# A change to a kernel

A Trainium2 kernel in raw Bass. Each change is traced through the code before it is run; then its result is given, and at the end why.

## The inputs

From the reference program:

~~~python
D_MODEL = 1024
BATCH = 1
SEQ = 512
DEPTH = 2
HEAD_DIM = 64
QBLOCK = 128
N_A = 8
N_B = 8
N_B_KV = 2
WINDOW = 128
N_C = 8
N_IDX = 8
D_IDX = 32
TOPK_MAX = 256
N_D = 8
Q_LORA = 256
KV_LORA = 128
QK_NOPE = 64
QK_ROPE = 32
V_DIM = 64
ROPE_THETA = 10000.0
REL_BUCKETS = 32
REL_MAX_EXACT = 16
REL_MAX_DIST = 128
REL_SLOTS = N_B + N_C
D_FF = 4 * D_MODEL
EPS = 1e-6
EVEN_SIZES = (N_A * HEAD_DIM, N_A * HEAD_DIM, N_A * HEAD_DIM, N_A,
              N_B * HEAD_DIM, N_B_KV * HEAD_DIM, N_B_KV * HEAD_DIM)
EVEN_IN = sum(EVEN_SIZES)
EVEN_OUT = N_A * HEAD_DIM + N_B * HEAD_DIM
ODD_SIZES = (N_C * HEAD_DIM, HEAD_DIM, HEAD_DIM,
             N_IDX * D_IDX, D_IDX, N_IDX,
             Q_LORA, KV_LORA, QK_ROPE)
ODD_IN = sum(ODD_SIZES)
ODD_OUT = N_C * HEAD_DIM + N_D * V_DIM
kernel_name = "hybrid_fox_swa_dsa_mla_trunk"
_drawn_inputs = setup_inputs
def setup_inputs(seed: int = 0) -> dict:
    key = jax.random.key(seed)
    ks = jax.random.split(key, 20)
    NE = (DEPTH + 1) // 2
    NO = DEPTH // 2
    f32 = jnp.float32
    def nrm(k, shape, fan_in):
        return jax.random.normal(k, shape, f32) * (fan_in ** -0.5)
    def gain(k, shape):
        return 1.0 + 0.02 * jax.random.normal(k, shape, f32)
    return {
        "x": jax.random.normal(ks[0], (BATCH, SEQ, D_MODEL), f32),
        "norm_mix_e": gain(ks[1], (NE, D_MODEL)),
        "w_in_e": nrm(ks[2], (NE, D_MODEL, EVEN_IN), D_MODEL),
        "b_forget": 2.0 + 0.5 * jax.random.normal(ks[3], (NE, N_A), f32),
        "sink_logits": 0.5 * jax.random.normal(ks[4], (NE, N_B), f32),
        "w_out_e": nrm(ks[5], (NE, EVEN_OUT, D_MODEL), EVEN_OUT),
        "norm_mix_o": gain(ks[6], (NO, D_MODEL)),
        "w_in_o": nrm(ks[7], (NO, D_MODEL, ODD_IN), D_MODEL),
        "norm_cq": gain(ks[8], (NO, Q_LORA)),
        "norm_ckv": gain(ks[9], (NO, KV_LORA)),
        "w_uq": nrm(ks[10], (NO, Q_LORA, N_D * (QK_NOPE + QK_ROPE)), Q_LORA),
        "w_ukv": nrm(ks[11], (NO, KV_LORA, N_D * (QK_NOPE + V_DIM)), KV_LORA),
        "w_out_o": nrm(ks[12], (NO, ODD_OUT, D_MODEL), ODD_OUT),
        "norm_mlp": gain(ks[13], (DEPTH, D_MODEL)),
        "w_mlp1": nrm(ks[14], (DEPTH, D_MODEL, D_FF), D_MODEL),
        "w_mlp2": nrm(ks[15], (DEPTH, D_FF, D_MODEL), D_FF),
        "rel_bias": 0.5 * jax.random.normal(ks[16], (REL_BUCKETS, REL_SLOTS), f32),
        "norm_final": gain(ks[17], (D_MODEL,)),
    }
def setup_inputs(seed=0):
    import zlib
    import numpy as np
    out = dict(_drawn_inputs(seed))
    spreads = {}
    factors = {'norm_mix_e': 4.436,
     'sink_logits': 8.0,
     'norm_mix_o': 5.97,
     'norm_cq': 8.0,
     'norm_ckv': 8.0,
     'norm_final': 2.868}
    for name, (base, spread) in spreads.items():
        noise = np.random.default_rng([zlib.crc32(name.encode()), seed]).standard_normal(out[name].shape)
        drawn = base * np.exp(spread * noise) if base else spread * noise
        out[name] = __import__('jax').numpy.asarray(drawn.astype(out[name].dtype))
    for name, factor in factors.items():
        out[name] = (out[name] * factor).astype(out[name].dtype)
    return out
~~~

## The kernel

This version passes the check below. Parts that the changes do not touch are left out, as marked.

~~~python
from contextlib import ExitStack
import numpy as np
import concourse.bass as bass
from concourse import mybir
F32 = mybir.dt.float32
F32R = mybir.dt.float32r
BF16 = mybir.dt.bfloat16
ALU = mybir.AluOpType
ACT = mybir.ActivationFunctionType
AX = mybir.AxisListType
P = 128
D = 1024
KT = D // P
S = 512
NQ = S // P
# ... lines 16 to 20 left out
HD = 64
NH = 8
W = 128
# ... lines 24 to 31 stand in the diff
EVEN_IN, ODD_IN = 2312, 1352
C_LEN, B_LEN = S + P - 1, 2 * W + P - 1
N_GATE = 2 + 2 * NH
def shape_constants():
# ... lines 36 to 58 left out
    rope = np.zeros((P, S), np.float32)
# ... lines 60 to 64 left out
    return {"c_onehot": onehot, "c_fixed": np.ascontiguousarray(fixed), "c_rope": rope}
N_SETUP = 5 + 64 // NH
# ... lines 67 to 73 stand in the diff
        return [(f"ka{i}", 512 + P * i), (f"qa{i}", P * i), (f"va{i}", 1024 + P * i)]
    even = pair(0)[:1] + [("fa", 1536)] + pair(0)[1:] + pair(1) + pair(2)[:2] + pair(3)[:1] + pair(2)[2:] + pair(3)[1:2] \
        + [("kb", 2056)] + pair(3)[2:] + [("qb0", 1544), ("vb", 2184)] + [(f"qb{i}", 1544 + P * i) for i in range(1, 4)]
    odd = [("nar", 896), ("qi0", 640), ("qi1", 768), ("cq0", 936), ("cq1", 1064), ("ckv", 1192), ("kv", 512)] \
        + [(f"qc{i}", P * i) for i in range(4)]
    return even, odd
EVEN, ODD = slab_plan()
# ... lines 81 to 86 left out
OUT_TILES_AT = {10: ((0, 0, 1),), 11: ((0, 1, 2),), 12: ((0, 2, 3),), 13: ((0, 3, 4),), 14: ((0, 4, 6),), 15: ((1, 0, 3),)}
# ... lines 88 to 95 stand in the diff
N_MLP0 = N_OUT0 + KT
N_IN1 = N_MLP0 + 2 * KT * GROUPS
N_OUT1 = N_IN1 + len(ODD)
N_MLP1 = N_OUT1 + KT
# ... lines 100 to 104 left out
def trunk(nc, x, norm_mix_e, w_in_e, b_forget, sink_logits, w_out_e, norm_mix_o, w_in_o, norm_cq, norm_ckv,
          w_uq, w_ukv, w_out_o, norm_mlp, w_mlp1, w_mlp2, rel_bias, norm_final,
          c_onehot, c_fixed, c_rope, out):
    with ExitStack() as ctx:
        def sb(name, shape, dt=F32):
            return ctx.enter_context(nc.sbuf_tensor(name, shape, dt))
        def sem(name):
            return ctx.enter_context(nc.semaphore(name))
        bank = [ctx.enter_context(nc.psum_tensor(f"bank{i}", [P, 512], F32)) for i in range(8)]
        bias_rows = nc.dram_tensor("bias_rows", (2 * NH, 1024), F32, kind="Internal").ap()
        flip_r = sb("flip_r", [P, P], F32R)
        ones = sb("ones", [P, P])
# ... lines 117 to 130 left out
        rstd_q = sb("rstd_q", [P, S])
        rstd_k = sb("rstd_k", [P, S])
        sqsum = sb("sqsum", [P, S])
        sq = sb("sq", [P, 2, S])
        tbuf = sb("tbuf", [P, 2, S])
        strip_raw = sb("strip_raw", [P, 2, S])
        strip_h = sb("strip_h", [P, 2, S], F32R)
        strip_l = sb("strip_l", [P, 2, S], F32R)
        rope = sb("rope", [P, S])
        probs = sb("probs", [P, 2, 1280])
        probT_h = sb("probT_h", [P, 1280], F32R)
        probT_l = sb("probT_l", [P, 1280], F32R)
# ... lines 143 to 182 left out
        vd = tiles(NQ, 2 * NH * HD)
# ... lines 184 to 186 left out
        cq = (tiles(2), tiles(2))
        ckv = (take(S), take(S))
        kc = (take(S), take(S))
# ... lines 190 to 193 left out
        kr = [[kd[a][HD * (1 - e):HD * (2 - e), e, :] for e in range(2)] for a in range(2)]
        rstd_odd = mask_c[:, 0:2 * S].bitcast(F32)
# ... lines 196 to 205 left out
        qc_raw = [rope[:, :], strip_raw[:, 0, :], strip_raw[:, 1, :], rstd[:, :]]
        diag = [sqsum, sq[:, 1, :]]
        onehot = strip_raw[0:BUCKETS + 1, :, :].rearrange("p a b -> p (a b)")
        bias_out = strip_raw[0:2 * NH, :, :].rearrange("p a b -> p (a b)")
# ... lines 210 to 216 stand in the diff
        setup_loaded = sem("setup_loaded")
# ... lines 218 to 228 left out
        w_lo = sem("w_lo")
        slab_done = sem("slab_done")
        slab_taken = sem("slab_taken")
        p_hi = sem("p_hi")
# ... lines 233 to 236 left out
        sq_ready = sem("sq_ready")
# ... lines 238 to 243 left out
        norm_ready = sem("norm_ready")
# ... lines 245 to 263 left out
        pt_lo = sem("pt_lo")
        o_ready = sem("o_ready")
        o_hi = sem("o_hi")
        o_pair_lo = sem("o_pair_lo")
        o_half = sem("o_half")
        o_sum = sem("o_sum")
# ... lines 270 to 282 left out
        relu_ready = sem("relu_ready")
# ... lines 284 to 289 stand in the diff
        mask_ready = sem("mask_ready")
# ... lines 291 to 301 left out
        odd_ready = sem("odd_ready")
# ... lines 303 to 307 left out
        kr_hi = sem("kr_hi")
        kr_ready = sem("kr_ready")
# ... lines 310 to 351 left out
        def attention(j):
            return "ABDC"[j // NH]
        def pt_parts(j):
            if attention(j) == "B":
                return [(0, 3, 0, 0, 256), (1, 3, 256, 128, 256), (2, 5, 0, 256, 256), (3, 5, 256, 384, 128)]
            if attention(j) == "A":
                return [(0, 3, 0, 0, 512), (1, 5, 0, 128, 384), (3, 5, 384, 384, 128), (2, 3, 0, 256, 256)]
            return [(0, 3, 0, 0, 512), (1, 4, 0, 128, 384), (3, 4, 384, 384, 128), (2, 5, 0, 256, 256)]
# ... lines 360 to 365 left out
        def pt_bank_of(j, i):
            banks = [b for _, b, _, _, _ in pt_parts(j)]
            return sum(1 for k in range(i) if banks[k + 1] != banks[k])
        def pt_before(j):
            return sum(len(pt_banks(i)) for i in range(j))
# ... lines 371 to 397 left out
        def v_rank(name):
            return [e[0] for e in EVEN if e[0][0] == "v"].index(name)
        def v_tile(name):
            return vb if name == "vb" else pairs[int(name[2]) % 2]["v"]
# ... lines 402 to 407 stand in the diff
            return sum(1 for i in range(j) if attention(i) in "BC")
        def prep_rank(j):
            return sum(1 for i in range(j) if attention(i) in "ABC")
        def out_bank(j):
            if j < 2 * NH:
                return bank[6]
            return bank[7] if attention(j) == "D" or j % 2 else bank[6]
# ... lines 415 to 422 left out
        def head_steps(first, last):
            return range(first - 4, last)
# ... lines 425 to 533 left out
        def _(pe):
            mm = nc.tensor.matmul
            def product(dst, lhs, rhs, start=True, stop=True, check=True):
# ... lines 537 to 543 stand in the diff
                    if tile_wait:
                        tile_wait(k)
                    cols = slice(width * k, width * (k + 1))
                    last = product(dst, (wh[:, slot, cols], wl[:, slot, cols]), (acts[0][:, k, :], acts[1][:, k, :]),
                                   start=k == 0, stop=k == KT - 1)
                    if k == KT - 1:
# ... lines 550 to 555 stand in the diff
                for k in ks:
                    cols = slice(P * k, P * (k + 1))
                    w = weights(n)
                    last = product(pj(n)[:, :], (w[0][:, cols], w[1][:, cols]), (act(0, k), act(1, k)),
                                   start=k == whole[0], stop=k == whole[-1])
# ... lines 561 to 573 stand in the diff
                mm(bank[0][:, :], ones[:, :], sq[:, 0, :], start=True, stop=True).then_inc(spread_done, 1)
            def turn_values(n, b):
                pe.wait_ge(slab_taken, n + 1)
# ... lines 577 to 580 left out
            def mlp_group(n0, H0, norm, g):
                base = n0 + 16 * g
                for s in range(2 * KT):
                    n = base + s
                    pe.wait_ge(slab_taken, n - 3)
                    if s < KT:
                        wait = (lambda k: pe.wait_ge(xg_lo, XG_BEFORE[norm] + k + 1)) if s == 0 else None
                        part = {0: lambda: sum_squares(norm), 1: lambda: spread(norm)}.get(s) if isinstance(g, int) else None
                        slab(n, (n0 + s) % 2, pj(n0 + s)[:, :], xn, wait, norm_part=part, after=4 - s)
                    else:
                        wait = (lambda k: pe.wait_ge(h_lo, 8 * g + (H0 + k + 1))) if s == KT else None
                        slab(n, (n0 + s) % 2, pj(n0 + s)[:, :], hid, wait)
# ... lines 593 to 596 left out
            def scores(j):
# ... lines 598 to 603 stand in the diff
                    pe.wait_ge(dq_lo, h + 1)
# ... lines 605 to 610 left out
                if j == 2 * NH:
                    pe.wait_ge(dv_lo, 4)
                    pe.wait_ge(dk_taken, 1)
                    pe.wait_ge(kr_ready, 1)
                for i, (blk, b, col, width, _) in enumerate(units(j)):
# ... lines 616 to 620 left out
                    if kind == "B":
                        t = h // 2
                        kv = h // 4
# ... lines 624 to 668 left out
            def turn_probs(j, parts_of=lambda kind: range(4)):
# ... lines 670 to 680 left out
                for i in parts_of(attention(j)):
                    kt, b, col, q0, nq = parts[i]
                    if i == 0 or parts[i - 1][1] != b:
                        bank_left(j, pt_bank_of(j, i))
                    for q in range(q0, q0 + nq, P):
                        blk = q // P
                        _, _, _, width, pcol = unit_of(j, blk)
# ... lines 688 to 698 left out
            def values_of(j, dst, stationary, check=True):
                for i, (kt, b, col, q0, nq) in enumerate(pt_parts(j)):
                    pe.wait_ge(pt_lo, pt_before(j) + pt_bank_of(j, i) + 1)
                    pc = 512 * pt_bank_of(j, i) + col
                    out_q = dst[:, q0:q0 + nq]
                    mm(out_q, stationary(kt), probT_h[:, pc:pc + nq], start=i == 0, stop=False, skip_group_check=not check)
                    last = mm(out_q, stationary(kt), probT_l[:, pc:pc + nq], start=False, stop=i == 3,
                              skip_group_check=not check)
                last.then_inc(o_ready, 1)
            def values(j):
# ... lines 709 to 721 stand in the diff
                if j:
                    pe.wait_ge(o_sum, j)
                tile = v_tile(EVEN[head_slabs(j)[1]][0])
                e = (j % NH) // 4 if attention(j) == "B" else j % 2
                values_of(j, out_bank(j), lambda kt: tile[:, kt, P * e:P * (e + 1)], attention(j) != "B")
            def latent_query(h):
                if h == 0:
                    pe.wait_ge(p_lo, SPLIT0 + 4)
                    pe.wait_ge(low_lo, N_LOW)
# ... lines 731 to 737 stand in the diff
                    last = product(query_bank(h)[:, :],
                                   (wuq[0][:, k, P * h:P * (h + 1)], wuq[1][:, k, P * h:P * (h + 1)]),
                                   (cq[0][:, k, :], cq[1][:, k, :]), start=k == 0, stop=k == 1)
                last.then_inc(dq_ready, 1)
            def latent_keys(t):
                if t == 0:
                    pe.wait_ge(norm_ready, NORMS.index("ckv") + 1)
                else:
                    pe.wait_ge(dq_taken, 2 * t + 1)
                product(key_bank(t)[:, :], (wuk[0][:, P * t:P * (t + 1)], wuk[1][:, P * t:P * (t + 1)]),
                        ckv).then_inc(dk_ready, 1)
            def heads(first, last, steps):
                for s in steps:
                    if first <= s + 2 < last:
                        scores(s + 2)
                    if latent(first, s + 4):
                        latent_query((s + 4) % NH)
                    if first <= s:
                        values(s)
                    if first <= s + 1 < last:
                        turn_probs(s + 1)
                    if latent(first, s + 4) and s % 2 == 0:
                        latent_keys((s + 4) % NH // 2)
            def first_slab(n, norm_part=None, after=KT - 1):
# ... lines 762 to 766 left out
                slab(n, n % 2, pj(n)[0:rows, :], (xh, xl), (lambda k: pe.wait_ge(xg_lo, k + 1)) if n == 0 else None,
                     width=rows, norm_part=norm_part, after=after)
# ... lines 769 to 853 left out
            for n in range(N_OUT0 + 3, N_OUT0 + KT):
                if n >= N_OUT0 + 4:
                    pe.wait_ge(slab_taken, n - 3)
                else:
# ... lines 858 to 872 stand in the diff
                                           ident[0:8, 0:8])
            last.then_inc(wi_turned, 1)
            for i in range(N_IDX):
# ... lines 876 to 882 left out
                for blk in (1, 2, 3):
# ... lines 884 to 886 left out
                    qs = slice(P * blk, P * (blk + 1))
# ... lines 888 to 899 stand in the diff
# ... lines 900 to 902 left out
# ... lines 903 to 921 stand in the diff
            pe.wait_ge(slab_taken, N_END)
            sum_squares("final")
# ... lines 924 to 934 left out
        def _(act):
            def copy(dst, src, scale=1.0):
                return nc.scalar.activation(dst, src, ACT.Copy, scale=scale)
            def split(slot, loaded, free):
                act.wait_ge(raw_loaded[slot], loaded)
                if free is not None:
                    act.wait_ge(slab_done, free)
                copy(wh[:, slot, :], raw[:, slot, :]).then_inc(w_hi, 1)
# ... lines 943 to 946 left out
            def split_slab(n):
                if n < N_END:
                    split(n % 2, raw_count(n), n - 1 if n >= 2 else None)
# ... lines 950 to 952 left out
            def f32(ap):
                return ap.bitcast(F32)
# ... lines 955 to 966 left out
            def root(norm):
                act.wait_ge(rec_ready, NORMS.index(norm) + 1)
                nc.scalar.activation(fin[:, 2, :], fin[:, 1, :], ACT.Sqrt).then_inc(root_ready, 1)
# ... lines 970 to 1077 left out
            def load_exp():
                nc.scalar.activation(spare[:, :], ones[:, 0:1], ACT.Exp)
# ... lines 1080 to 1099 left out
            def output_half(s):
# ... lines 1101 to 1107 left out
                act.wait_ge(o_ready, s + 1)
# ... lines 1109 to 1115 stand in the diff
                act.wait_ge(slab_taken, N_OUT1)
                copy(xh[0:HD, i, :], qc_raw[i][0:HD, :])
                copy(xl[HD:P, i, :], qc_raw[i][HD:P, :]).then_inc(late_hi, 1)
            def latent_key_hi(h):
# ... lines 1120 to 1124 left out
                copy(kd[0][rows, e, :], tbuf[rows, 1, :]).then_inc(dk_hi, 1)
# ... lines 1126 to 1242 left out
            mlp(N_MLP0, 0, "mlp0", "mix_o", low=True)
            p0 = SPLIT0
# ... lines 1245 to 1258 stand in the diff
                    if i:
                        act.wait_ge(idx_added, 3 * (i - 1) + blk)
                    else:
# ... lines 1262 to 1305 stand in the diff
            mlp(N_MLP1, KT * GROUPS, "mlp1", "final")
            root("final")
            act.wait_ge(fin_ready, 1)
            for a in range(NQ):
# ... lines 1310 to 1312 left out
                copy(otok[:, a % 2, 512:1024], bank[1 + (2 * a + 1) % 6][:, :], fin[:, 3, a:a + 1]).then_inc(fin_a, 1)
        @block.gpsimd
        def _(pool):
            def sub(dst, a, b):
                return nc.gpsimd.tensor_tensor(dst, a, b, ALU.subtract)
            def split(slot, n):
                pool.wait_ge(w_hi, n + 1)
                if isinstance(n, int) and n == FA:
                    sub(repeated(wl[:, slot, :]), gate_raw(), repeated(wh[:, slot, :].bitcast(F32))).then_inc(w_lo, 1)
                else:
                    w = weights(n) if isinstance(n, int) else (wh[:, slot, :], wl[:, slot, :])
                    sub(w[1], raw[:, slot, :], w[0].bitcast(F32)).then_inc(w_lo, 1)
# ... lines 1325 to 1369 left out
            def pair_lo(s):
                tile, _ = out_tile(s)
# ... lines 1372 to 1381 left out
            def late_low(i):
                pool.wait_ge(late_hi, i + 1)
                pool.wait_ge(diag_made, i + 2)
                sub(xh[HD:P, i, :], qc_raw[i][0:HD, :], xh[0:HD, i, :].bitcast(F32)).then_inc(late_lo, 1)
                pool.wait_ge(late_lo, 2 * i + 1)
                sub(xl[0:HD, i, :], qc_raw[i][HD:P, :], xl[HD:P, i, :].bitcast(F32)).then_inc(late_lo, 1)
                pool.wait_ge(late_lo, 2 * i + 2)
            def split_query(h):
                slot = h % 2
                pool.wait_ge(dq_hi, h + 1)
                sub(qd[1][:, slot, :], tbuf[:, 0, :], qd[0][:, slot, :].bitcast(F32)).then_inc(dq_lo, 1)
            def split_key(h):
                e = h % 2
# ... lines 1395 to 1401 stand in the diff
                    pool.wait_ge(dk_lo, h + 1)
            def output_lo(j):
                tile, _ = out_tile(j)
                pool.wait_ge(o_hi, j + 1)
                sub(att(1, tile), o_f32(j), att(0, tile).bitcast(F32)).then_inc(att_lo, 1)
# ... lines 1407 to 1413 left out
            def split_key_index():
                pool.wait_ge(p_hi, SPLIT0 + 1)
                sub(ki[1][0:32, :], tbuf[0:32, N_IN1 % 2, :], ki[0][0:32, :].bitcast(F32)).then_inc(ki_lo, 1)
            def split_query_index(i):
                pool.wait_ge(p_hi, SPLIT0 + i + 2)
# ... lines 1419 to 1436 left out
            for n in range(N_IN1 - 2 * KT, N_IN1 + 3):
                split(n % 2, n)
                m = n - (N_IN1 - KT) - 2
                if 0 <= m < KT:
# ... lines 1441 to 1460 stand in the diff
            mlp(N_MLP1, GROUPS)
        @block.vector
        def _(dve):
# ... lines 1464 to 1467 left out
            def sub(dst, a, b):
                return v.tensor_tensor(dst, a, f(b), ALU.subtract)
            def mean_squares(norm, sums):
                width = {"cq": Q_LORA, "ckv": KV_LORA}.get(norm, D)
                dve.wait_ge(sum_ready, NORMS.index(norm) + 1)
                own.link(v.tensor_scalar(fin[:, 0, :], sums, 1.0 / width, EPS, ALU.mult, ALU.add))
                v.reciprocal(fin[:, 1, :], fin[:, 0, :]).then_inc(rec_ready, 1)
            def refined_root(norm):
                ms, b, y = fin[:, 0, :], fin[:, 1, :], fin[:, 2, :]
                dve.wait_ge(root_ready, NORMS.index(norm) + 1)
# ... lines 1478 to 1487 left out
            def spread_factors(norm):
                token_factors(norm)
                diagonal(norm)
            def take_factors(norm, dst, factor=None):
                dve.wait_ge(spread_done, NORMS.index(norm) + 1)
                if factor is None:
                    last = v.tensor_copy(dst, bank[0][:, :])
                else:
                    last = v.tensor_tensor(dst, bank[0][:, :], factor, ALU.mult)
                last.then_inc(norm_ready, 1)
                dve.wait_ge(norm_ready, NORMS.index(norm) + 1)
# ... lines 1499 to 1501 left out
            def take_slab(n, scale=1.0, dst=None):
                dve.wait_ge(slab_done, n + 1)
                if n in (N_IN1 + 2, N_IN1 + 3, N_IN1 + 4) and dst is None:
                    dve.wait_ge(p_hi, SPLIT0 + n - N_IN1 - 1)
                    if n == N_IN1 + 2:
                        dve.wait_ge(ki_lo, 1)
                        dve.wait_ge(ki_spread, 1)
                    else:
                        dve.wait_ge(qi_lo, n - N_IN1 - 2)
                elif n >= N_IN1 + 2 and dst is None:
                    dve.wait_ge(p_lo, SPLIT0 + n - N_IN1 - 4)
                elif 2 <= n < N_OUT0 and n - 2 != FA and dst is None:
                    dve.wait_ge(p_lo, placed(n - 2))
                v.scalar_tensor_tensor(tbuf[:, n % 2, :] if dst is None else dst, pj(n)[:, :], scale, rstd[:, :], ALU.mult, ALU.mult)\
                    .then_inc(slab_taken, 1)
            def add_squares(norm, m):
                dve.wait_ge(sq_ready, SQ_BEFORE[norm] + m + 1)
                if m > 1:
                    dve.wait_ge(sq_added, ADD_BEFORE[norm] + m - 1)
                v.tensor_tensor(sqsum[:, :], sqsum[:, :], sq[:, m % 2, :], ALU.add).then_inc(sq_added, 1)
# ... lines 1522 to 1527 left out
            def projected(p, name, n):
# ... lines 1529 to 1553 left out
                elif name == "kb":
                    for kv in range(2):
                        rows = slice(HD * kv, HD * (kv + 1))
# ... lines 1557 to 1564 stand in the diff
                    norm = "cq" if name[0:2] == "cq" else "ckv"
# ... lines 1566 to 1573 stand in the diff
            s0, s1, q0 = sq[0:64, 0, :], sq[0:64, 1, :], rstd_q[0:64, :]
            def gate_taken():
# ... lines 1576 to 1578 left out
                v.tensor_scalar(t0, t0, bfor[0:64, :], None, ALU.add).then_inc(slab_taken, 1)
                dve.wait_ge(slab_taken, FA + 1)
                v.scalar_tensor_tensor(s0, t0, -1.0, t0, ALU.mult, ALU.min).then_inc(fg_in, 1)
            def gate_after_exp():
# ... lines 1583 to 1585 left out
                v.tensor_scalar(q0, s0, -0.5, 1.5, ALU.mult, ALU.add).then_inc(fg_in, 1)
# ... lines 1587 to 1659 left out
            def outputs_summed(s):
                _, r = out_tile(s)
                dve.wait_ge(o_half, s + 1)
                o = o_f32(s)[r:r + HD, :]
                v.tensor_tensor(o, out_bank(s)[HD:P, :], o, ALU.add).then_inc(o_sum, 1)
            def last_output_lo():
                j = 2 * NH - 1
                tile, _ = out_tile(j)
                dve.wait_ge(o_hi, j + 1)
                sub(att(1, tile), o_f32(j), att(0, tile)).then_inc(att_last_lo, 1)
            def first_step(s):
# ... lines 1671 to 1688 left out
                for n in slabs_of(s):
                    take_slab(n, HD ** -0.5 if EVEN[n][0][0] == "q" else 1.0)
                    if n in V_INSIDE:
# ... lines 1692 to 1699 stand in the diff
                        maxima(s + 2)
                    if s > 3 * NH:
# ... lines 1702 to 1714 stand in the diff
                scale = float((HD + ROPE) ** -0.5)
# ... lines 1716 to 1719 left out
                if h == 1:
                    dve.wait_ge(odd_ready, 1)
                v.scalar_tensor_tensor(tbuf[:, 0, :], query_bank(h)[:, :], scale, factor, ALU.mult, ALU.mult)\
                    .then_inc(dq_taken, 1)
# ... lines 1724 to 1729 stand in the diff
                for blk in (1, 2, 3):
                    c0, w = SC[blk]
                    last = v.max(best8[:, blk - 1, :], score[:, c0:c0 + w])
                own.link(last)
                for blk in (1, 2, 3):
                    c0, w = SC[blk]
                    last = v.match_replace(score[:, c0:c0 + w], best8[:, blk - 1, :], score[:, c0:c0 + w], TAKEN)
                own.link(last)
            def rotate(t):
# ... lines 1739 to 1741 left out
                for r in (0, ROPE):
                    v.tensor_tensor(kr64[r:r + ROPE, :], a, b, ALU.add).then_inc(kr_rotated, 1)
# ... lines 1744 to 1779 left out
            p0 = SPLIT0
            v.memset(score[:, :], 0.0).then_inc(score_clear, 1)
            rsqrt("mix_o", rstd[:, :])
            take_slab(N_IN1)
# ... lines 1784 to 1797 stand in the diff
                    if i:
                        dve.wait_ge(idx_added, 3 * (i - 1) + blk)
# ... lines 1800 to 1843 stand in the diff
            token_factors("final")
# ... lines 1845 to 1867 left out
~~~

## The check

Each version is built for the chip and then run in the instruction-level simulator with its race detector on. The run must end, and the outputs must be finite and agree with the reference within bounds. A version can fail by a data race, a semaphore race, a deadlock, NaN or inf, wrong values, a read of memory that it has not written, or a refusal by the build. The simulator fills memory that was never written with NaN and refuses most reads of bytes that still belong to an earlier tile. The race detector takes semaphore waits and drains, with what follows from them, as order. Queue order serves between TensorE's matmuls and transposes, except in the row-tile case below; on another engine it does not order a compute instruction's write after an earlier compute instruction's read, whatever the distance. It also counts as data races, when nothing orders them, two engines on one PSUM bank and 32-partition quadrant, reads included; two matmuls from different row tiles of one tiling mode into one bank and quadrant; and two Pool instructions in which different Q7 cores both read or both write the same 16 partitions, the cores being counted from each operand's start partition. A wait on an engine's compute instruction covers its earlier compute instructions. Most reads of SBUF or PSUM bytes last written under another tensor's name are refused, padding included.

## Change 1, to the kernel above

~~~diff
--- before.py
+++ after.py
@@ -24,8 +24,8 @@
 N_IDX, D_IDX = 8, 32
 TOPK = min(256, S // 4)
 ROUNDS = TOPK // 8
-ROUNDS_AT = (0, 0, 0, 1, 1, 1, 2, 1, 2, 1, 1)
-EARLY_ROUNDS = sum(ROUNDS_AT)
+EARLY_ROUNDS = 9
+FIRST_ROUND_STEP = 15
 ROPE = 32
 Q_LORA, KV_LORA = 256, 128
 BUCKETS, MAX_EXACT, MAX_DIST = 32, 16, 128
@@ -67,7 +67,7 @@
 NORMS = ("mix_e", "mlp0", "mix_o", "cq", "ckv", "mlp1", "final")
 NORM_TILES = (KT, KT, KT, 2, 1, KT, KT)
 SQ_BEFORE = {k: sum(NORM_TILES[1:i]) for i, k in enumerate(NORMS)}
-ADD_BEFORE = {k: SQ_BEFORE[k] - (i - 1) for i, k in enumerate(NORMS)}
+ADD_BEFORE = {k: sum(n - 1 for m, n in zip(NORMS[1:i], NORM_TILES[1:i]) if m != "cq") for i, k in enumerate(NORMS)}
 XG_BEFORE = {"mix_e": 0, "mlp0": KT, "mix_o": 2 * KT, "mlp1": 3 * KT, "final": 4 * KT}
 def slab_plan():
     def pair(i):
@@ -88,8 +88,7 @@
 LAST_OUT_TILES = ((1, 3, 7), (0, 6, 7), (2, 0, 1))
 W_SPARE = 21
 SPARE_STEP1 = 28
-IDX_TILES = (((2, 3), (2, 4)), ((2, 5), (2, 6)), ((2, 7),), ((3, 0), (3, 1), (3, 2)), ((3, 3),), ((3, 4),), ((3, 5),), ((3, 6),))
-QI1_HEAD = 3
+IDX_TILES = tuple(((3 + (2 + 2 * i) // 8, (2 + 2 * i) % 8), (3 + (3 + 2 * i) // 8, (3 + 2 * i) % 8)) for i in range(N_IDX))
 N_IN0 = 0
 N_OUT0 = N_IN0 + len(EVEN)
 SPLIT0 = len(EVEN) - 1
@@ -210,7 +209,7 @@
         g_rows = rstd_q[0:N_GAIN, 0:P]
         table = rstd_k[0:BUCKETS + 1, 2 * P:2 * P + 2 * NH]
         w_scaled = rstd_q[0:N_IDX, :]
-        kr64 = strip_raw[64:128, 1, :]
+        kr64 = strip_raw[0:64, 1, :]
         raw_loaded = [sem("raw_loaded0"), sem("raw_loaded1")]
         fixed_loaded = sem("fixed_loaded")
         gains_loaded = sem("gains_loaded")
@@ -284,6 +283,9 @@
         idx_added = sem("idx_added")
         score_clear = sem("score_clear")
         causal_cut = sem("causal_cut")
+        kr_lo = sem("kr_lo")
+        kc_lo = sem("kc_lo")
+        kc_ready = sem("kc_ready")
         ki_lo = sem("ki_lo")
         ki_spread = sem("ki_spread")
         qi_lo = sem("qi_lo")
@@ -402,6 +404,8 @@
         def v_halves(t):
             v4 = t[:, :, :].rearrange("p a (e c) -> p a e c", c=P)
             return v4[:, :, :, 0:HD], v4[:, :, :, HD:P]
+        def summed_before(j):
+            return sum(1 for i in range(j) if attention(i) != "D")
         def strip_count(j):
             return sum(1 for i in range(j + 1) if attention(i) in "BC" and i % 2 == j % 2)
         def t5_rank(j):
@@ -537,7 +541,7 @@
                 mm(dst, lhs[0], rhs[0], start=start, stop=False, skip_group_check=not check)
                 mm(dst, lhs[0], rhs[1], start=False, stop=False, skip_group_check=not check)
                 return mm(dst, lhs[1], rhs[0], start=False, stop=stop, skip_group_check=not check)
-            def slab(n, slot, dst, acts, tile_wait=None, width=P, norm_part=None, after=KT - 1):
+            def slab(n, slot, dst, acts, tile_wait=None, width=P, norm_part=None, after=KT - 1, hooks={}):
                 pe.wait_ge(w_hi, n + 1)
                 pe.wait_ge(w_lo, n + 1)
                 for k in range(KT):
@@ -550,6 +554,8 @@
                         last.then_inc(slab_done, 1)
                     if norm_part and k == after:
                         norm_part()
+                    if k in hooks:
+                        hooks[k]()
             def slab_tiles(n, ks, whole, act=lambda a, k: (xh, xl)[a][:, k, :]):
                 pe.wait_ge(w_hi, n + 1)
                 pe.wait_ge(w_lo, n + 1)
@@ -561,13 +567,15 @@
                 if ks[-1] == whole[-1]:
                     last.then_inc(slab_done, 1)
             def sum_squares(norm):
-                if norm == "ckv":
-                    pe.wait_ge(norm_ready, NORMS.index(norm))
-                    pe.wait_ge(sq_ready, SQ_BEFORE[norm] + 1)
+                if norm in ("cq", "ckv"):
+                    pe.wait_ge(sq_ready, SQ_BEFORE[norm] + NORM_TILES[NORMS.index(norm)])
                 else:
                     pe.wait_ge(sq_added, ADD_BEFORE[norm] + NORM_TILES[NORMS.index(norm)] - 1)
+                second = sq[:, 1, :] if norm == "cq" else None
                 for a in range(NQ):
-                    last = mm(bank[0][:, a:a + 1], sqsum[:, P * a:P * (a + 1)], ones[:, 0:1], start=True, stop=True)
+                    last = mm(bank[0][:, a:a + 1], sqsum[:, P * a:P * (a + 1)], ones[:, 0:1], start=True, stop=second is None)
+                    if second is not None:
+                        last = mm(bank[0][:, a:a + 1], second[:, P * a:P * (a + 1)], ones[:, 0:1], start=False, stop=True)
                 last.then_inc(sum_ready, 1)
             def spread(norm):
                 pe.wait_ge(diag_ready, NORMS.index(norm) + 1)
@@ -598,6 +606,8 @@
                 kind, h, slot = attention(j), j % NH, j % 2
                 if kind in "ABC":
                     pe.wait_ge(prep_ready, prep_rank(j) + 1)
+                if j == 3 * NH:
+                    pe.wait_ge(kc_ready, 1)
                 if kind in "AB":
                     pe.wait_ge(p_lo, placed(head_slabs(j)[0]))
                 if kind == "D":
@@ -709,13 +719,22 @@
                 h = j % NH
                 if attention(j) == "D":
                     if j > 2 * NH:
-                        pe.wait_ge(o_sum, j)
-                    values_of(j, out_bank(j), lambda kt: vd[:, kt, P * h:P * (h + 1)])
+                        pe.wait_ge(o_half, j)
+                    dst = out_bank(j)[0:HD, :]
+                    for i, (kt, b, col, q0, nq) in enumerate(pt_parts(j)):
+                        pe.wait_ge(pt_lo, pt_before(j) + pt_bank_of(j, i) + 1)
+                        pc = 512 * pt_bank_of(j, i) + col
+                        c = P * h
+                        last = product(dst[:, q0:q0 + nq], (vd[:, kt, c:c + HD], vd[:, kt, c + HD:c + P]),
+                                       (probT_h[:, pc:pc + nq], probT_l[:, pc:pc + nq]), start=i == 0, stop=i == 3)
+                    last.then_inc(o_ready, 1)
                 else:
                     if j == 3 * NH:
                         pe.wait_ge(dk_taken, NH // 2)
+                    elif j == 3 * NH + 1:
+                        pe.wait_ge(o_half, j - 1)
                     else:
-                        pe.wait_ge(o_sum, j - 1)
+                        pe.wait_ge(o_sum, summed_before(j - 1))
                     values_of(j, out_bank(j), lambda kt: vc[:, kt, :])
             def first_values(j):
                 pe.wait_ge(p_lo, placed(head_slabs(j)[1]))
@@ -731,7 +750,7 @@
                 else:
                     pe.wait_ge(dq_taken, h)
                 if h == 2:
-                    pe.wait_ge(slab_taken, N_OUT1)
+                    pe.wait_ge(slab_taken, N_IN1 + 8)
                 if h >= 3 and h % 2:
                     pe.wait_ge(dk_taken, (h + 1) // 2)
                 for k in range(2):
@@ -858,15 +877,16 @@
                     pe.wait_ge(o_sum, 2 * NH)
                 slab_tiles(n, range(KT), range(KT), att)
             mlp(N_MLP0, 0, "mlp0")
-            def input_slab(i, norm_part=None, after=KT - 1):
+            def input_slab(i, hooks={}):
                 n = N_IN1 + i
                 pe.wait_ge(slab_taken, n - 3)
                 slab(n, n % 2, pj(n)[:, :], (xh, xl), (lambda k: pe.wait_ge(xg_lo, 2 * KT + k + 1)) if i == 0 else None,
-                     norm_part=norm_part, after=after)
-            input_slab(0, lambda: sum_squares("mix_o"), 4)
-            input_slab(1, lambda: spread("mix_o"), 3)
-            pe.wait_ge(slab_taken, N_IN1 - 1)
-            slab_tiles(N_IN1 + 2, range(3), range(KT))
+                     hooks=hooks)
+            input_slab(0, {4: lambda: sum_squares("mix_o")})
+            input_slab(1, {3: lambda: spread("mix_o")})
+            input_slab(2)
+            pe.wait_ge(slab_taken, N_IN1)
+            slab_tiles(N_IN1 + 3, range(2), range(KT))
             pe.wait_ge(wi_scaled, 1)
             for a in range(NQ):
                 last = nc.tensor.transpose(bank[3][:, 8 * a:8 * a + 8], w_scaled[:, P * a:P * (a + 1)],
@@ -888,12 +908,10 @@
                     product(bank[blk - 1][:, 0:w], (qi[0][r:r + 32, i // 4, qs], qi[1][r:r + 32, i // 4, qs]),
                             (ki[0][r:r + 32, 0:w], ki[1][r:r + 32, 0:w])).then_inc(idx_ready, 1)
                 for m, k in IDX_TILES[i]:
-                    if (m, k) == (3, 0):
-                        pe.wait_ge(slab_taken, N_IN1)
+                    if k == 0:
+                        pe.wait_ge(slab_taken, N_IN1 + m - 3)
                     slab_tiles(N_IN1 + m, [k], range(KT))
-            slab_tiles(N_IN1 + 3, [KT - 1], range(KT))
-            input_slab(4)
-            input_slab(5)
+            slab_tiles(N_IN1 + 5, range(2, KT), range(KT))
             def latent_values(a):
                 if a == 0:
                     pe.wait_ge(p_lo, SPLIT0 + 3)
@@ -903,19 +921,23 @@
                 ts = slice(P * a, P * (a + 1))
                 product(bank[1 + a % 2][:, :], (ckv[0][:, ts], ckv[1][:, ts]), wuv).then_inc(dv_ready, 1)
             pe.wait_ge(relu_ready, 3 * N_IDX)
-            input_slab(6, lambda: sum_squares("cq"), 2)
-            input_slab(7, lambda: spread("cq"), 2)
-            pe.wait_ge(norm_ready, NORMS.index("cq") + 1)
-            sum_squares("ckv")
+            def cq_read():
+                pe.wait_ge(norm_ready, NORMS.index("cq") + 1)
+                sum_squares("ckv")
+            def first_latents():
+                heads(2 * NH, 4 * NH, steps1[:1])
+            input_slab(6, {2: lambda: sum_squares("cq")})
+            input_slab(7, {1: lambda: spread("cq"), 6: cq_read})
             pe.wait_ge(widx_ready, 1)
             turn_values(N_IN1 + 6, 3)
-            input_slab(8, lambda: spread("ckv"))
+            input_slab(8, {1: lambda: spread("ckv"), 6: first_latents})
             latent_values(0)
             latent_values(1)
-            input_slab(9, lambda: heads(2 * NH, 4 * NH, steps1[:1]), 3)
+            input_slab(9, {4: lambda: heads(2 * NH, 4 * NH, steps1[1:2])})
             latent_values(2)
             latent_values(3)
-            input_slab(10, lambda: heads(2 * NH, 4 * NH, steps1[1:2]), 3)
+            input_slab(10, {4: lambda: heads(2 * NH, 4 * NH, steps1[2:3])})
+            heads(2 * NH, 4 * NH, steps1[3:-1])
             heads(2 * NH, 4 * NH, steps1[2:-1])
             out_projection(N_OUT1, 32)
             mlp(N_MLP1, KT * GROUPS, "mlp1")
@@ -1109,7 +1131,10 @@
                 copy(o_f32(s)[r:r + HD, :], out_bank(s)[0:HD, :]).then_inc(o_half, 1)
             def output_hi(s):
                 tile, r = out_tile(s)
-                act.wait_ge(o_sum, s + 1)
+                if attention(s) == "D":
+                    act.wait_ge(o_half, s + 1)
+                else:
+                    act.wait_ge(o_sum, summed_before(s + 1))
                 dst = att(0, tile) if s < 2 * NH else xh[:, tile, :]
                 copy(dst[r:r + HD, :], o_f32(s)[r:r + HD, :]).then_inc(o_hi, 1)
             def late_query(i):
@@ -1245,14 +1270,14 @@
             root("mix_o")
             split_slab(N_IN1 + 2)
             projected(p0, "nar", N_IN1)
+            split_slab(N_IN1 + 3)
             projected(p0 + 1, "qi0", N_IN1 + 1)
             act.wait_ge(ki_lo, 1)
             for r in range(32, P, 32):
                 last = copy(ki[1][r:r + 32, :], f32(ki[1][0:32, :]))
             last.then_inc(ki_spread, 1)
+            projected(p0 + 2, "qi1", N_IN1 + 2)
             for i in range(N_IDX):
-                if i == QI1_HEAD:
-                    projected(p0 + 2, "qi1", N_IN1 + 2)
                 for blk in (1, 2, 3):
                     c0, w = SC[blk]
                     act.wait_ge(idx_ready, 3 * i + blk)
@@ -1262,44 +1287,47 @@
                         act.wait_ge(low_lo, N_LOW)
                     nc.scalar.activation(relu[:, c0:c0 + w], bank[blk - 1][:, 0:w], ACT.Relu,
                                          scale=float(D_IDX ** -0.5)).then_inc(relu_ready, 1)
-                if i == 0:
-                    split_slab(N_IN1 + 3)
-                if i == QI1_HEAD:
-                    split_slab(N_IN1 + 4)
+                if i in (1, 5):
+                    split_slab(N_IN1 + 4 + i // 4)
+                if i == 4:
+                    projected(p0 + 3, "cq0", N_IN1 + 3)
+            split_slab(N_IN1 + 6)
+            projected(p0 + 4, "cq1", N_IN1 + 4)
             act.wait_ge(kr_rotated, 2)
-            for slot in range(2):
-                last = copy(kr[0][slot], kr64)
-            last.then_inc(kr_hi, 1)
+            copy(kr[0][1], kr64)
+            copy(kr[0][0], kr64).then_inc(kr_hi, 1)
+            act.wait_ge(kr_lo, 1)
+            copy(kr[1][0], f32(kr[1][1])).then_inc(kr_ready, 1)
             def latent_values_hi(a):
                 act.wait_ge(diag_ready, NORMS.index("ckv") + 1)
                 act.wait_ge(dv_ready, a + 1)
                 copy(v_halves(vd)[0][:, a], bank[1 + a % 2][:, :].rearrange("p (h c) -> p h c", h=NH),
                      fin[:, 3, a:a + 1]).then_inc(dv_hi, 1)
             steps = head_steps(2 * NH, 4 * NH)
-            for i in range(3, len(ODD)):
-                n = N_IN1 + i
-                if i in (4, 5):
-                    projected(p0 + i - 1, ODD[i - 1][0], n - 1)
-                if i == 6:
-                    projected(p0 + 5, "ckv", n - 1)
-                    root("cq")
-                if i == 8:
-                    act.wait_ge(norm_ready, NORMS.index("cq") + 1)
-                    copy(rstd_odd[0:HD, :], rstd_q[HD:P, :])
-                    copy(rstd_odd[HD:P, :], rstd_q[0:HD, :]).then_inc(odd_ready, 1)
-                    root("ckv")
-                    projected(p0 + 6, "kv", N_IN1 + 6)
-                if i == 9:
-                    load_exp()
-                    latent_values_hi(0)
-                    latent_values_hi(1)
-                    heads(2 * NH, 4 * NH, steps[:1])
-                if i == 10:
-                    latent_values_hi(2)
-                    latent_values_hi(3)
-                    heads(2 * NH, 4 * NH, steps[1:2])
-                split_slab(n + 2)
-            heads(2 * NH, 4 * NH, steps[2:])
+            projected(p0 + 5, "ckv", N_IN1 + 5)
+            split_slab(N_IN1 + 7)
+            root("cq")
+            split_slab(N_IN1 + 8)
+            act.wait_ge(norm_ready, NORMS.index("cq") + 1)
+            copy(rstd_odd[0:HD, :], rstd_q[HD:P, :])
+            copy(rstd_odd[HD:P, :], rstd_q[0:HD, :]).then_inc(odd_ready, 1)
+            root("ckv")
+            load_exp()
+            projected(p0 + 6, "kv", N_IN1 + 6)
+            split_slab(N_IN1 + 9)
+            heads(2 * NH, 4 * NH, steps[:1])
+            split_slab(N_IN1 + 10)
+            latent_values_hi(0)
+            latent_values_hi(1)
+            act.wait_ge(kc_lo, 1)
+            copy(kc[1][HD:P, :], f32(kc[1][0:HD, :])).then_inc(kc_ready, 1)
+            heads(2 * NH, 4 * NH, steps[1:2])
+            split_slab(N_OUT1)
+            latent_values_hi(2)
+            latent_values_hi(3)
+            heads(2 * NH, 4 * NH, steps[2:3])
+            split_slab(N_OUT1 + 1)
+            heads(2 * NH, 4 * NH, steps[3:])
             output_half(4 * NH - 1)
             output_hi(4 * NH - 1)
             out_projection(N_OUT1, "mlp1")
@@ -1395,7 +1423,8 @@
                 pool.wait_ge(dk_hi, h + 1)
                 if e:
                     pool.wait_ge(dq_lo, h + 1)
-                    pool.wait_ge(w_lo, N_OUT1 + 2)
+                    if h == 1:
+                        pool.wait_ge(w_lo, N_OUT1 + 1)
                 rows = slice(HD * e, HD * (e + 1))
                 sub(kd[1][rows, e, :], tbuf[rows, 1, :], kd[0][rows, e, :].bitcast(F32)).then_inc(dk_lo, 1)
                 if e:
@@ -1441,20 +1470,27 @@
                     low(m)
                 if n == N_IN1 + 1:
                     cut_future()
+            steps = head_steps(2 * NH, 4 * NH)
             split_key_index()
+            split((N_IN1 + 3) % 2, N_IN1 + 3)
             split_query_index(0)
-            split((N_IN1 + 3) % 2, N_IN1 + 3)
             split_query_index(1)
             for n in range(N_IN1 + 4, N_IN1 + 7):
                 split(n % 2, n)
-            steps = head_steps(2 * NH, 4 * NH)
-            for n in range(N_IN1 + 7, N_OUT1 + 2):
+            pool.wait_ge(kr_hi, 1)
+            sub(kr[1][1], kr64, kr[0][1].bitcast(F32)).then_inc(kr_lo, 1)
+            for n in range(N_IN1 + 7, N_IN1 + 9):
                 split(n % 2, n)
-                if n == N_OUT1 - 1:
-                    heads(2 * NH, 4 * NH, steps[:1])
-                if n == N_OUT1:
-                    heads(2 * NH, 4 * NH, steps[1:2])
-            heads(2 * NH, 4 * NH, steps[2:])
+            pool.wait_ge(p_hi, SPLIT0 + 7)
+            sub(kc[1][0:HD, :], tbuf[0:HD, (N_IN1 + 6) % 2, :], kc[0][0:HD, :].bitcast(F32)).then_inc(kc_lo, 1)
+            split((N_IN1 + 9) % 2, N_IN1 + 9)
+            heads(2 * NH, 4 * NH, steps[:1])
+            split((N_IN1 + 10) % 2, N_IN1 + 10)
+            heads(2 * NH, 4 * NH, steps[1:2])
+            split(N_OUT1 % 2, N_OUT1)
+            heads(2 * NH, 4 * NH, steps[2:3])
+            split((N_OUT1 + 1) % 2, N_OUT1 + 1)
+            heads(2 * NH, 4 * NH, steps[3:])
             pair_lo(4 * NH - 1)
             for n in range(N_OUT1 + 3, N_MLP1):
                 split(n % 2, n)
@@ -1557,8 +1593,6 @@
                         for d in range(2):
                             last = sub(kb[1][HD * d:HD * (d + 1), kv, :], t[rows, :], kb[0][rows, kv, :])
                 elif name == "kv":
-                    for d in range(2):
-                        sub(kc[1][HD * d:HD * (d + 1), :], t[0:HD, :], kc[0][0:HD, :])
                     b = bank[3][:, :].rearrange("p (a c) -> p a c", a=NQ)
                     last = sub(vc[:, :, HD:P], b[:, :, HD:P], vc[:, :, 0:HD])
                 elif name[0:2] == "cq" or name == "ckv":
@@ -1566,8 +1600,6 @@
                     m = int(name[2]) if norm == "cq" else 0
                     hi, lo = (cq[0][:, m, :], cq[1][:, m, :]) if norm == "cq" else ckv
                     g = GAIN[norm] + m
-                    if m:
-                        add_squares("cq", 1)
                     last = v.scalar_tensor_tensor(lo, t, gain[:, g:g + 1], f(hi), ALU.mult, ALU.subtract)
                 last.then_inc(p_lo, 1)
             t0, t1 = probs[0:64, 1, 0:512], probs[0:64, 1, 512:1024]
@@ -1692,8 +1724,6 @@
                         projected(placed(n) - 1, EVEN[n][0], n)
             def heads(first, last, steps):
                 for s in steps:
-                    if first < s <= 3 * NH:
-                        outputs_summed(s - 1)
                     if first <= s:
                         probs_lo(s)
                     if first <= s + 2 < last:
@@ -1702,13 +1732,13 @@
                         outputs_summed(s - 1)
                     if latent(first, s + 4):
                         take_latent_query((s + 4) % NH)
-                    if 0 <= s + 2 - first < ROUNDS - EARLY_ROUNDS:
+                    if 0 <= s - FIRST_ROUND_STEP < ROUNDS - EARLY_ROUNDS:
                         top8()
                     if first <= s + 2 < last:
                         sums(s + 2)
                     if latent(first, s + 4) and s % 2 == 0:
                         take_latent_keys((s + 4) % NH // 2)
-                    if s + 2 - first == ROUNDS - EARLY_ROUNDS - 1:
+                    if s - FIRST_ROUND_STEP == ROUNDS - EARLY_ROUNDS - 1:
                         v.tensor_scalar(mask_c[:, :], score[:, :], 0.5 * TAKEN, NEG, ALU.is_gt, ALU.mult)\
                             .then_inc(mask_ready, 1)
             def take_latent_query(h):
@@ -1724,6 +1754,8 @@
             def take_latent_keys(t):
                 if t:
                     dve.wait_ge(dk_lo, 2 * t)
+                else:
+                    dve.wait_ge(kc_lo, 1)
                 dve.wait_ge(dk_ready, t + 1)
                 v.tensor_tensor(tbuf[:, 1, :], key_bank(t)[:, :], rstd_k[:, :], ALU.mult).then_inc(dk_taken, 1)
             def top8():
@@ -1784,14 +1816,17 @@
             dve.wait_ge(slab_taken, N_IN1 + 1)
             rotate(tbuf[:, N_IN1 % 2, :])
             take_slab(N_IN1 + 1)
+            take_slab(N_IN1 + 2)
             dve.wait_ge(wi_turned, 1)
             v.tensor_copy(widx[:, :, :].rearrange("p a b -> p (a b)"), bank[3][:, 0:NQ * N_IDX]).then_inc(widx_ready, 1)
             dve.wait_ge(widx_ready, 1)
             dve.wait_ge(low_lo, N_LOW)
             dve.wait_ge(causal_cut, 1)
             for i in range(N_IDX):
-                if i == QI1_HEAD:
-                    take_slab(N_IN1 + 2)
+                if i == 4:
+                    take_slab(N_IN1 + 3)
+                if i == 6:
+                    projected(p0 + 3, "cq0", N_IN1 + 3)
                 for blk in (1, 2, 3):
                     c0, w = SC[blk]
                     dve.wait_ge(relu_ready, 3 * i + blk)
@@ -1800,44 +1835,43 @@
                     v.scalar_tensor_tensor(score[:, c0:c0 + w], relu[:, c0:c0 + w], widx[:, blk, i:i + 1],
                                            score[:, c0:c0 + w], ALU.mult, ALU.add).then_inc(idx_added, 1)
             dve.wait_ge(idx_added, 3 * N_IDX)
-            dve.wait_ge(kr_hi, 1)
-            for slot in range(2):
-                last = sub(kr[1][slot], kr64, kr[0][1 - slot] if slot else kr[0][slot])
-            last.then_inc(kr_ready, 1)
             def latent_values_lo(a):
                 dve.wait_ge(dv_hi, a + 1)
                 hi, lo = v_halves(vd)
                 v.scalar_tensor_tensor(lo[:, a], bank[1 + a % 2][:, :].rearrange("p (h c) -> p h c", h=NH), fin[:, 3, a:a + 1],
                                        f(hi[:, a]), ALU.mult, ALU.subtract).then_inc(dv_lo, 1)
             steps = head_steps(2 * NH, 4 * NH)
-            for i in range(3, len(ODD)):
-                n = N_IN1 + i
-                if i >= 9:
-                    heads(2 * NH, 4 * NH, steps[i - 9:i - 8])
-                if i < 7:
-                    take_slab(n)
-                else:
-                    take_slab(n, HD ** -0.5, qc_raw[i - 7])
-                if i in (3, 4):
-                    projected(p0 + i, ODD[i][0], n)
-                if i == 5:
-                    projected(p0 + 5, "ckv", n)
-                    spread_factors("cq")
-                if i == 6:
-                    take_factors("cq", rstd_q[:, :], rope[:, :])
-                if i == 7:
-                    spread_factors("ckv")
-                    projected(p0 + 6, "kv", n - 1)
-                if i == 8:
-                    take_factors("ckv", rstd_k[:, :])
-                    latent_values_lo(0)
-                    latent_values_lo(1)
-                if i == 9:
-                    latent_values_lo(2)
-                    latent_values_lo(3)
-                for _ in range(ROUNDS_AT[i]):
-                    top8()
-            heads(2 * NH, 4 * NH, steps[2:])
+            take_slab(N_IN1 + 4)
+            top8()
+            projected(p0 + 4, "cq1", N_IN1 + 4)
+            top8()
+            take_slab(N_IN1 + 5)
+            projected(p0 + 5, "ckv", N_IN1 + 5)
+            spread_factors("cq")
+            top8()
+            take_slab(N_IN1 + 6)
+            take_factors("cq", rstd_q[:, :], rope[:, :])
+            top8()
+            top8()
+            spread_factors("ckv")
+            take_slab(N_IN1 + 7, HD ** -0.5, qc_raw[0])
+            projected(p0 + 6, "kv", N_IN1 + 6)
+            top8()
+            take_factors("ckv", rstd_k[:, :])
+            top8()
+            heads(2 * NH, 4 * NH, steps[:1])
+            take_slab(N_IN1 + 8, HD ** -0.5, qc_raw[1])
+            latent_values_lo(0)
+            latent_values_lo(1)
+            top8()
+            heads(2 * NH, 4 * NH, steps[1:2])
+            take_slab(N_IN1 + 9, HD ** -0.5, qc_raw[2])
+            latent_values_lo(2)
+            latent_values_lo(3)
+            top8()
+            heads(2 * NH, 4 * NH, steps[2:3])
+            take_slab(N_IN1 + 10, HD ** -0.5, qc_raw[3])
+            heads(2 * NH, 4 * NH, steps[3:])
             outputs_summed(4 * NH - 1)
             out_projection(N_OUT1, "mlp1")
             mlp(N_MLP1, KT * GROUPS, "mlp1", "final")
~~~

### Trace

1. The diff, hunk by hunk.
- Constants: `EARLY_ROUNDS = 9`, `FIRST_ROUND_STEP = 15`; `ADD_BEFORE` leaves out "cq"; `IDX_TILES` becomes two tiles per index head.
- `kr64` moves to partitions 0:64 of `strip_raw[:, 1, :]`; new semaphores `kr_lo`, `kc_lo`, `kc_ready`; new `summed_before`.
- PE: `slab` gains `hooks`; `sum_squares("cq")` adds `sq[:, 1, :]` by a second matmul into `bank[0]`; `scores` waits on `kc_ready` at j = 24; D values go to `out_bank(j)[0:HD]` and wait on `o_half`; C values wait on `o_half` or `o_sum`; `latent_query(2)` waits on `slab_taken >= N_IN1 + 8`.
- PE odd layer: slabs reordered; `heads` called with `steps1[:1]`, `[1:2]`, `[2:3]`, then a new `heads(..., steps1[3:-1])`.
- ACT: `output_hi` waits; reordered projections and splits; `kr`, `kc[1][HD:P]` copies; heads `[:1]`, `[1:2]`, `[2:3]`, `[3:]`.
- Pool: `split_key` wait changed; `kr[1][1]` and `kc[1][0:HD]` subtractions; heads in four calls.
- DVE: `kc[1]` subs, `add_squares("cq", 1)` and D `outputs_summed` removed; `top8` placement; `take_latent_keys(0)` waits on `kc_lo`; heads in four calls.

2. Top-k rounds. TOPK = 128, ROUNDS = 16. The flat DVE list holds 2 + 1 + 2 + 1 + 1 + 1 + 1 = 9 `top8()` calls. In `heads`, `0 <= s - 15 < 7` gives s = 15..21, seven rounds. `head_steps(16, 32)` is `range(12, 32)`, so all seven occur and the mask is built at s = 21. The total is 16 and matches `ROUNDS`.

3. `IDX_TILES`. i = 0 gives (3,2),(3,3); i = 2 gives (3,6),(3,7); i = 3 gives (4,0),(4,1); i = 6 gives (4,6),(4,7); i = 7 gives (5,0),(5,1). Slab 3 has tiles 0 and 1 before the loop and slab 5 has `range(2, KT)` after it. Each slab gets all eight tiles once, so `slab_done` rises once per slab.

4. `ADD_BEFORE`. Old values: cq 14, ckv 15, mlp1 15, final 22. New values: cq 14, ckv 14, mlp1 14, final 21. The drop of one matches the removed `add_squares("cq", 1)`. The new cq wait is `sq_ready >= 16 + 2`, both squares. In `bank[0]` each column's group opens and closes before the next `start=True`; the Trainium skill, "PSUM — Partial Sum Buffer", states that such a start clears bits and leaves data, so columns already finished keep their sums.

5. `o_sum` counts. `summed_before(j)` counts non-D heads: 16 for j in 16..24, and j − 8 above 24. DVE now sums only for `s > 3 * NH` (heads 24..30) plus head 31 at the end, so `o_sum` climbs from 16 to 24. ACT's `output_hi(24)` waits for `summed_before(25)` = 17, the sum of head 24. PE's `values(26)` waits for `summed_before(25)` = 17, head 24, which shares `bank[6]`. `values(25)` writes `bank[7]` after `o_half >= 24`, ACT's read of head 23. These counts are reachable.

6. PE's step list. The printed diff ends this hunk with
`+ heads(2 * NH, 4 * NH, steps1[3:-1])`
followed by the unchanged
`heads(2 * NH, 4 * NH, steps1[2:-1])`.
The definition of `steps1` is left out. In the passing code it was consumed as `[:1]`, `[1:2]`, `[2:-1]`, beside `steps[:1]`, `[1:2]`, `[2:]` on the other engines, which fixes it as the same sequence from s = 12. PE now runs s = 12, 13, 14 in hooks, s = 15 onward in the new call, and then s = 14 onward a second time. ACT, Pool and DVE run each step once. Does the second pass stall, or does it do damage?

7. Second pass, the waits. At s = 14 it issues `scores(16)`. The printed waits are `dq_lo >= 1`, `dv_lo >= 4`, `dk_taken >= 1` and `kr_ready >= 1`. All are thresholds that the first pass has already passed, so none holds PE back. `latent_query(2)` follows, since it ran at s + 4 = 18 in the first pass. Its waits are `dq_taken >= 2` and `slab_taken >= N_IN1 + 8`, both long met. `values(16)` at s = 16 waits on `pt_lo` at first-pass values. On the printed lines no wait of the second pass blocks.

8. Second pass, the writes. The first pass ends with the last heads still in the pipe. `turn_probs` writes the banks of `pt_parts`: 3, 4 and 5 for C and D heads. `values(s)` writes `bank[6]` or `bank[7]` and raises `o_ready`; ACT's `output_half(s)` reads it with `copy(o_f32(s)[r:r + HD, :], out_bank(s)[0:HD, :])`, and DVE's `outputs_summed(s)` reads `out_bank(s)[HD:P, :]`. In the second pass `values(16)` writes `out_bank(16)` = `bank[7]`, partitions 0:64. The guard `if j > 2 * NH` skips the `o_half` wait for j = 16, and `values(17)` waits only for `o_half >= 17`. `turn_probs(16)` at s = 15 rewrites banks 3, 4 and 5 behind `bank_left`, whose body is left out but whose arguments are those of head 16. The other engines' reads of banks 3, 4 and 5 for heads 29 to 31 come after every count these waits name, so nothing printed orders them before the new TensorE writes. The same skill page states that a TensorE write and another engine's access on one bank and quadrant collide. The missing order is there on every schedule, because it is structural.

9. Second pass, the increments. `latent_query(2)` raises `dq_ready` a ninth time. Its consumers waited for at most 8, and PE's later waits on `o_half` and `o_sum` follow from them, so these extra increments come after those waits. `o_ready` is different. With `steps1[-1]` = 31, `values(31)` is not in either slice, and `values(16)` of the second pass would give the 32nd increment that ACT's `output_half(31)` waits for. That is a semaphore fault, but it is reached at s = 16. It comes after `scores(16)` and `latent_query(2)` at s = 14 and `turn_probs(16)` at s = 15. The score banks come from `units(j)`, which is left out, and the increment at the end of `scores` is also not printed.

10. Remaining places before the second pass.
- `rotate` writes `kr64`, in `strip_raw[:, 1, :]`, which is `qc_raw[2]`, rewritten by `take_slab(N_IN1 + 9, ...)`. Pool's read of `kr64` precedes `split(N_IN1 + 9)` on Pool, whose `w_lo` gates PE's slab and so `slab_done`. That chain covers the read.
- `kc[1][0:HD]` reads `tbuf[:, (N_IN1 + 6) % 2]`; `take_latent_keys(0)` overwrites `tbuf[:, 1, :]` only after `kc_lo >= 1`.
- Pool's `sub(kr[1][1], kr64, kr[0][1])` has all three operands on partitions 0:64 in SBUF, legal for that engine.
- `latent_query(2)` in the slab 10 hook needs `slab_taken >= N_IN1 + 8`; DVE takes slab 7 before its first `heads`, so no cycle forms there.

11. Weighing. Steps 2 to 5 and 10 close. The repeated call in step 6 is certain and runs steps 14 to 30 twice on TensorE alone. Its waits are already met, so a hang is unlikely to come first. Its first matmuls overwrite score and transpose banks that ScalarE and VectorE may still be reading for the last heads. The surplus `o_ready` increment and the wrong values come later in PE's order. The forecast is a data race on PSUM at the start of the second pass, with a semaphore race as the next most likely report.

Verdict before the run: it fails with a data race (chance of passing: 3 in 100).

### Result

The version failed with a data race.

~~~text
PsumBankConflict: PSUM bank conflict (core 0): PE WRITE(bank6) and the earlier Activation READ(bank6) both use PSUM bank 6, partitions 0-31, and nothing orders them: the earlier instruction is Activation instruction #644 and engine PE is only synchronized with Activation instructions through #642.
Prior Instruction I-8007 : ACT Activation wait:S[o_ready]>=31 out=[dt.float32@sq_set:[[1024, 64], [1, 512]]] in=[dt.float32@bank6_set:[[512, 64], [1, 512]], 0, 1, 0] func=ActivationFunctionType.Copy  update:S[o_half]++1
Current Instruction I-4515 :  PE Matmult wait:S[slab_taken]>=99 out=[dt.float32@bank6_set:[[512, 128], [1, 512]]] in=[dt.float32r@ur_set+14336:[[19456, 128], [1, 512]], dt.float32r@ur_set+8448:[[19456, 128], [1, 128]]] start_tensor_calc=True stop_tensor_calc=False tile_size=(128, 128) tile_position=(0, 0) 
~~~

## Trying a fix

Step 6 found it: `steps1[2:-1]` stayed behind `steps1[3:-1]`. The matmul waiting for `slab_taken` >= 99, `N_IN1 + 8`, is likely the second pass's `latent_query(2)`; it writes bank 6 while ACT's `output_half(30)`, the read waiting for `o_ready` >= 31, is unordered. Dropping the repeat restores one pass.

~~~diff
--- before.py
+++ after.py
@@ -939,5 +939,4 @@
             input_slab(10, {4: lambda: heads(2 * NH, 4 * NH, steps1[2:3])})
             heads(2 * NH, 4 * NH, steps1[3:-1])
-            heads(2 * NH, 4 * NH, steps1[2:-1])
             out_projection(N_OUT1, 32)
             mlp(N_MLP1, KT * GROUPS, "mlp1")
~~~

TensorE now runs steps 12, 13 and 14 in the hooks and 15 to 30 once, as the other engines do, and `o_ready` keeps one increment per head. The patch adds no wait and takes no space. The remaining risk is a fault hidden until now in left-out code: the new `o_sum` total of 24, the second square of "cq", or a bank shared by a latent query and a slab. The printed counts all close, so a pass is likely. Chance of passing: 83 in 100.

The patched version passed the check.

The run confirms that, with the repeated call gone, this check finds no further fault in the rest of the change; the patched version was not run on a chip. The patch cures the fault: TensorE takes each of the steps 12 to 30 once, as the other engines do. Step 31, which they also run, is still cut off on TensorE by the `-1`, as before the change; its values are left to code that is not printed. It adds no wait and gives up nothing of the change. That I-4515 belongs to `latent_query(2)` rests on the left-out `GROUPS` and `query_bank`, as the try's "likely" allows.

## Why change 1 failed

The deciding rule comes from the message and from the Trainium skill, "PSUM — Partial Sum Buffer": two engines on one bank and quadrant need a semaphore between them. A wait whose count names only work before the other engine's access supplies none.

In the kernel before the change, `steps1[2:-1]` was the only pass over these steps, so `latent_query(2)` ran before any C head used `bank[6]`.

A chip would be harmed (not run): the write can collide with the read or replace head 30's output, and the repeated `values(16)` supplies the 32nd `o_ready` increment meant for head 31.

The trace in hindsight. Step 6 decided it by spotting the repeated call, and step 7 showed that its printed waits were already met.

The reported pair was missed. Step 7 listed the waits of `latent_query(2)` but not its destination. Steps 8 and 11 blamed `bank[7]` and the score and transpose banks, while the message names `bank6`. Step 8 was also too wide about heads 29 and 30 on banks 3 to 5. The first pass's `values(30)` had already waited for the last `pt_lo` count of head 30, and queue order on TensorE carries that wait to the second pass. Reads of these banks that come before that increment were therefore ordered; `values(30)` names no count for head 31.

Steps 6, 8 and 9 rested on left-out lines (`steps1`, `bank_left`, `units`). The `o_ready >= 31` wait fits step 6's reading of `steps1`. In the first run a data race was reported before any hang or semaphore fault. The surplus `o_ready` increment of step 9 comes from the deleted line, so the patched version lacks it.

To carry over. When a change re-cuts a step list into slices, check on each engine that the slices, unchanged context lines included, cover the steps that the engine ran before, each exactly once. For a repeated step, whose threshold waits are already met, list every buffer it writes, PSUM banks included, against the accesses still in flight, and every semaphore it raises against the waits still to come.
